# A change to a kernel

A Trainium2 kernel in raw Bass. Each change is traced through the code before it is run; then its result is given, and at the end why.

## The inputs

From the reference program:

~~~python
D_MODEL = 1024
BATCH = 1
SEQ = 512
DEPTH = 1
DEC_BATCH = 8
DEC_SEQ = 1
PAST_LEN = 512
PAGE_SIZE = 128
HEAD_DIM = 64
HEADS_PER_GROUP = 4
DIL_GROUPS = ((128, 1), (512, 4), (2048, 16))
N_ATT_GROUPS = len(DIL_GROUPS)
ATT_WIDTH = N_ATT_GROUPS * HEADS_PER_GROUP * HEAD_DIM
ATT_OUT = HEADS_PER_GROUP * HEAD_DIM
QBLOCK = 128
POOL_WINDOWS = (2, 4, 8, 16)
N_POOL_GROUPS = len(POOL_WINDOWS)
POOL_WIDTH = D_MODEL // 2
POOL_GROUP = POOL_WIDTH // N_POOL_GROUPS
POOL_BUF = max(POOL_WINDOWS) - 1
SSM_WIDTH = D_MODEL // 2
SSM_GROUP_CH = 16
SSM_GROUPS = SSM_WIDTH // SSM_GROUP_CH
SSM_STATE = 64
N_BRANCH = 3
IN_COLS = 3 * ATT_WIDTH + POOL_WIDTH + SSM_WIDTH + N_BRANCH * D_MODEL
SPLIT_POINTS = (ATT_WIDTH, 2 * ATT_WIDTH, 3 * ATT_WIDTH,
                3 * ATT_WIDTH + POOL_WIDTH, 3 * ATT_WIDTH + POOL_WIDTH + SSM_WIDTH)
D_FF = ((8 * D_MODEL + 3 * 256 - 1) // (3 * 256)) * 256
ALPHA = (2 * DEPTH) ** 0.25
BETA = (8 * DEPTH) ** -0.25
LN_EPS = 1e-5
~~~

The reference program's inputs, by name, type and shape:

~~~text
x_prompt: float32 [1, 512, 1024]
x_sample: float32 [8, 1, 1024]
cache_k_w128: float32 [1, 8, 128, 4, 64]
cache_v_w128: float32 [1, 8, 128, 4, 64]
cache_k_w512: float32 [1, 8, 512, 4, 64]
cache_v_w512: float32 [1, 8, 512, 4, 64]
cache_k_w2048: float32 [1, 8, 512, 4, 64]
cache_v_w2048: float32 [1, 8, 512, 4, 64]
state_pool: float32 [1, 8, 15, 512]
state_ssm_re: float32 [1, 8, 32, 64]
state_ssm_im: float32 [1, 8, 32, 64]
w_in: float32 [1, 1024, 6400]
pool_w: float32 [1, 4, 128, 128]
pool_scale: float32 [1, 512]
ssm_lambda_re: float32 [1, 32, 64]
ssm_lambda_im: float32 [1, 32, 64]
ssm_b_re: float32 [1, 32, 64, 16]
ssm_b_im: float32 [1, 32, 64, 16]
ssm_c_re: float32 [1, 32, 16, 64]
ssm_c_im: float32 [1, 32, 16, 64]
ssm_d: float32 [1, 512]
ssm_log_step: float32 [1, 32]
ssm_w_glu: float32 [1, 512, 512]
w_br_att: float32 [1, 256, 1024]
w_br_pool: float32 [1, 512, 1024]
w_br_ssm: float32 [1, 512, 1024]
w_out: float32 [1, 1024, 1024]
ln1_g: float32 [1, 1024]
ln1_b: float32 [1, 1024]
ffn_w_gate: float32 [1, 1024, 2816]
ffn_w_up: float32 [1, 1024, 2816]
ffn_w_down: float32 [1, 2816, 1024]
ln2_g: float32 [1, 1024]
ln2_b: float32 [1, 1024]
~~~

## The kernel

This version passes the check below. Parts that the changes do not touch are left out, as marked.

~~~python
import math
from contextlib import ExitStack
import numpy as np
import concourse.bass as bass
from concourse import mybir
F32 = mybir.dt.float32
F32R = mybir.dt.float32r
I32 = mybir.dt.int32
ALU = mybir.AluOpType
ACT = mybir.ActivationFunctionType
AX = mybir.AxisListType
P = 128
D = 1024
SEQ, DEC = 512, 8
T = SEQ + DEC
HALF = T // 2
KD = D // P
FF = 2816
KF = FF // P
ATT = 768
N_GROUPS, HEADS, E = 3, 4, 64
# ... lines 22 to 28 left out
NT = SEQ // P
CH = 8
NC = SEQ // CH
ALPHA = 2.0 ** 0.25
EPS = 1e-5
BIG = 1e30
# ... lines 35 to 44 stand in the diff
    if PAN_POOLB <= p < PAN_QKV or PAN_GLU <= p < PAN_SSMBR:
# ... lines 46 to 53 stand in the diff
def qkv_panel(p):
    n = p - PAN_QKV
    return (n % 9) // 3, n % 3, n // 9
# ... lines 57 to 65 left out
ATT_STEPS = [(h, i) for h in range(HEADS) for i in reversed(range(NT))]
def keys_of(g, i):
    return [kt for kt in range(NT) if kt <= i and (g or kt >= i - 1)]
def quads_of(n):
    blocks = [(g, kt) for g in range(N_GROUPS) for kt in keys_of(g, ATT_STEPS[n][1])]
# ... lines 71 to 102 left out
    at = slots.index((PAN_DEC + 2, 0))
# ... lines 104 to 111 left out
def build(nc, ins, outs):
    (x_prompt, x_sample, ck128, cv128, ck512, cv512, ck2048, cv2048, state_pool, ssm_re, ssm_im, w_in, pool_w,
     pool_scale, lam_re, lam_im, b_re, b_im, c_re, c_im, ssm_d, log_step, w_glu, w_br_att, w_br_pool,
     w_br_ssm, w_out, ln1_g, ln1_b, w_gate, w_up, w_down, ln2_g, ln2_b) = ins
# ... lines 116 to 121 left out
    with ctx:
        ctx.enter_context(nc.allow_non_contiguous_dma(reason="per-feature vectors: one element per partition"))
        place = [((nc.sbuf_base + 31) // 32) * 32]
        def at(name, shape, dt, offset=None):
            size = 4 * int(np.prod(shape[1:]))
            where = place[0] if offset is None else offset
            if offset is None:
                place[0] += (size + 31) // 32 * 32
            return nc.alloc_sbuf_tensor_at(name, shape, dt, offset=where)
        def region(size):
            where = place[0]
            place[0] += (size + 31) // 32 * 32
            return where
# ... lines 135 to 142 stand in the diff
        tw = at("tw", [P, 2, T], F32)
        ident = at("ident", [P, P], F32)
        ones = at("ones", [P, P], F32)
# ... lines 146 to 152 left out
        small = at("small", [P, 64], F32)
# ... lines 154 to 157 left out
        ln1g, ln1b, ln2g, ln2b = (vecs[:, 8 * n:8 * n + 8] for n in range(4))
# ... lines 159 to 165 left out
        r1, r2, r3 = region(36 * 1024), region(18432), region(16640)
        r_u, r_y, r4 = region(8320), region(8320), region(22784)
# ... lines 168 to 211 left out
        ya_hi = at("ya_hi", [P, 2, T], F32R, r_y)
        ya_lo = at("ya_lo", [P, 2, T], F32R, r_y + 4160)
# ... lines 214 to 217 left out
        sc = at("sc", [P, 2, 1280], F32, r4)
        ptr = at("ptr", [P, 2, 512], F32, r4 + 10240)
        tdi = at("tdi", [P, 512], I32, r4)
        m_hi = at("m_hi", [P, KD, T], F32R, r1)
        m_lo = at("m_lo", [P, KD, T], F32R, r1 + 16640)
# ... lines 223 to 230 stand in the diff
        def rows(a):
            return a.rearrange("p (h t) -> p h t", h=2)
        sems = {}
        def sem(name):
            if name not in sems:
                sems[name] = ctx.enter_context(nc.semaphore(name))
            return sems[name]
        raw_full = [sem(f"raw_full{n}") for n in range(RAW)]
        hi_done, lo_done = sem("hi_done"), sem("lo_done")
        panel_done = sem("panel_done")
        drained = [sem(f"drained{n}") for n in range(4)]
# ... lines 242 to 246 left out
        v_bra, v_brp, v_brs = w_view(w_br_att), w_view(w_br_pool), w_view(w_br_ssm)
        v_gate, v_up, v_down = w_view(w_gate), w_view(w_up), w_view(w_down)
        def panel_source(p):
            if p < PAN_POOL:
                return v_in[:, :, COL_SSM + P * p:COL_SSM + P * (p + 1)]
            if p < PAN_POOLG:
                c = COL_POOL + P * (p - PAN_POOL)
                return v_in[:, :, c:c + P]
            if p < PAN_POOLB:
                c = COL_GATE + D + P * (p - PAN_POOLG)
                return v_in[:, :, c:c + P]
            if p < PAN_QKV:
                return v_brp[:, :, P * (p - PAN_POOLB):P * (p - PAN_POOLB + 1)]
            if p < PAN_GLU:
                kind, g, hc = qkv_panel(p)
                c = (0, COL_K, COL_V)[kind] + 256 * g + P * hc
                return v_in[:, :, c:c + P]
# ... lines 264 to 270 stand in the diff
            return v_brs[:, :, c:c + P] if p % 2 else v_in[:, :, COL_GATE + 2 * D + c:COL_GATE + 2 * D + c + P]
# ... lines 272 to 281 stand in the diff
                sent[name] = sent.get(name, 0) + 16
                sp.dma_start(dst, src).then_inc(sem(name), 16)
            for p in range(RAW):
                load(p, p, panel_source(p), panel_blocks(p), None)
# ... lines 286 to 295 left out
            for dst, src in loads:
                sp.dma_start(dst, src).then_inc(par_in, 16)
# ... lines 298 to 304 left out
            for dst, src in loads:
                sp.dma_start(dst, src).then_inc(vec_in, 16)
            assert len(loads) == N_VEC
            def stack(ct):
                sp.wait_ge(sem("stack_zeros"), ct + 1)
                for q in range(4):
# ... lines 311 to 315 left out
                    sp.dma_start(ust[ct][0:32, q, 1, NC:], u_ssm[r, ct, SEQ:T]).then_inc(sem(f"stacked{ct}"), 16)
            def cache_load(n):
                g, cache = n % 3, (cache_k, cache_v)[n // 3]
                keys, step = (P, DILATION[g]) if g < 2 else (PAST // DILATION[2], DILATION[2])
# ... lines 320 to 326 stand in the diff
                        sp.wait_ge(sem("state_staged"), ct + 1)
                        for n, (prompt, sample) in enumerate(((ssmre_p, ssmre_s), (ssmim_p, ssmim_s))):
                            store(prompt[0, 0].rearrange("(a g) p -> a (g p)", g=2)[4 * ct:4 * ct + 4], st_out[0:4, n, :],
# ... lines 330 to 332 left out
                    if step == "pool_old":
                        sp.wait_ge(sem("pool_staged"), 1)
                        store(pool_p[0, 0], stage_dec[0:PBUF, :], "pool_sent")
                        store(pool_s[0].rearrange("b s c -> (b s) c"), stage_dec[PBUF:PBUF + DEC, :], "pool_sent")
                    if step[0] in ("v_tokens", "k_tokens"):
                        name, hc, i = step
                        sp.wait_ge(sem(name), NT * hc + i + 1)
                        c = slice(P * hc, P * hc + P)
                        for g in range(N_GROUPS):
                            if g or i == NT - 1:
                                dst = (vp, kp)[name == "k_tokens"][g][0, 0].rearrange("t h e -> t (h e)")
# ... lines 344 to 346 left out
                if p == 10:
                    sp.wait_ge(drained[0], 2)
                    sp.wait_ge(drained[1], 2)
# ... lines 350 to 355 left out
                if p == PAN_DEC + 6:
                    sp.wait_ge(sem("o_split"), len(ATT_STEPS))
                    for n in range(5):
                        cache_load(n)
                if p == PAN_DEC + 8:
                    sp.wait_ge(sem("reps_done"), 3)
                    for g in range(N_GROUPS):
                        store(ks[g][0].rearrange("b s h e -> b (s h e)"), reps[1][0:32:4, g, :], "reps_sent")
                        store(vs[g][0].rearrange("b s h e -> b (s h e)"), reps[2][0:32:4, g, :], "reps_sent")
                if p == PAN_DEC + 10:
                    sp.wait_ge(sem("cache_scored"), 1)
                    cache_load(5)
# ... lines 368 to 373 stand in the diff
            with sp.Fori(0, KD) as i:
                k0 = 0
                for j, blocks in enumerate(DOWN_K):
# ... lines 377 to 387 stand in the diff
        def _(pool):
            count = [0]
            def link(ins):
                count[0] += 1
                ins.then_inc(sem("pool_seq"), 1)
                pool.wait_ge(sem("pool_seq"), count[0])
            def lo(slot, raw_slot, blocks, n):
                pool.wait_ge(hi_done, n + 1)
                nc.gpsimd.tensor_tensor(w_lo[:, slot, 0:blocks * P], raw[:, raw_slot, 0:blocks * P],
                                        w_hi[:, slot, 0:blocks * P].bitcast(F32), ALU.subtract).then_inc(lo_done, 1)
            nc.gpsimd.memset(ones[:, :], 1.0).then_inc(consts, 1)
# ... lines 399 to 427 left out
            for p in range(2, PAN_OUT):
                lo(p % RING, p % RAW, panel_blocks(p), p)
# ... lines 430 to 449 stand in the diff
                            ins = mm(ps[:, 2 * out_pair + h, 0:HALF], w, x[:, k0 + k, HALF * h:HALF * (h + 1)],
                                     start=(first and k == 0 and m == 0), stop=(last and k == blocks - 1 and m == 2))
                    if inner is not None:
                        if k == blocks - 1:
# ... lines 454 to 459 stand in the diff
                if p >= 2:
                    pe.wait_ge(drained[p % 2], p // 2)
                multiply(p % RING, panel_blocks(p), hi, lo, p % 2, inner=p)
            pe.wait_ge(consts, 2)
            for c in range(KD):
                if c == 0:
                    pe.wait_ge(x_in, 16 * (NT + 1))
# ... lines 467 to 641 left out
            def scores(n, g):
                h, i = ATT_STEPS[n]
                r = slice(64 * (h % 2), 64 * (h % 2) + 64)
                if n % 8 == 0 and g == 0:
                    pe.wait_ge(sem("k_tokens"), NT * (n // 8 + 1))
# ... lines 647 to 681 left out
                if name in todo:
                    todo[name](*args)
# ... lines 684 to 753 stand in the diff
            def hi(slot, raw_slot, blocks, n, turn, used=None):
                act.wait_ge(raw_full[raw_slot], turn)
                if used is not None:
                    act.wait_ge(panel_done, used)
                A(w_hi[:, slot, 0:blocks * P], raw[:, raw_slot, 0:blocks * P], ACT.Copy).then_inc(hi_done, 1)
            def hi_static(p):
                if p < PAN_END:
                    hi(p % RING, p % RAW, panel_blocks(p), p, 16 * (p // RAW + 1), p - RING + 1 if p >= RING else None)
# ... lines 762 to 766 left out
            for c in range(KD):
                act.wait_ge(sem("x_turned"), c + 1)
                A(x_hi[:, c, 0:SEQ], ps[:, 4 + c % 4, :], ACT.Copy).then_inc(sem("x_high"), 1)
            act.wait_ge(sem("x_turned"), KD + 1)
            A(x_hi[:, :, SEQ:T], ps[:, 0, 0:DEC * KD].rearrange("p (c b) -> p c b", b=DEC), ACT.Copy).then_inc(sem("x_high"), 1)
# ... lines 772 to 776 left out
            def evacuate(p):
                if p >= PAN_ATTB or PAN_POOLB <= p < PAN_QKV:
                    return
                act.wait_ge(panel_done, p + 1)
                b = 2 * (p % 2)
                if p < PAN_POOL:
# ... lines 783 to 787 left out
                    A(u_ssm[:, p, SEQ:T], ps[:, b + 1, 252:260], ACT.Copy).then_inc(drained[p % 2], 1)
                elif p < PAN_POOLG:
                    A(rows(upool[:, p - PAN_POOL, 16:16 + T]), pair(p % 2), ACT.Copy).then_inc(drained[p % 2], 1)
                elif p < PAN_POOLB:
                    A(rows(z[:, p - PAN_POOLG, :]), pair(p % 2), ACT.Tanh, scale=0.5).then_inc(drained[p % 2], 1)
                elif p >= PAN_ATTG:
# ... lines 794 to 797 left out
                    A(rows(tga[:, p - PAN_ATTG, :]), pair(p % 2), ACT.Tanh, scale=0.5).then_inc(drained[p % 2], 1)
# ... lines 799 to 805 left out
                elif p < PAN_GLU:
# ... lines 807 to 812 left out
                    dst = (q_t[:, hc, g, :], k_t[:, hc, g, :], v_t[:, g, :])[kind]
# ... lines 814 to 883 left out
            def decode_softmax():
                act.wait_ge(sem("s32_done"), 1)
                A(sc32[:, 0:291], sc32[:, 0:291], ACT.Exp, bias=small[0:32, 1:2], scale=0.125,
                  accum_out=small[0:32, 2:3]).then_inc(sem("e32_done"), 1)
                act.wait_ge(sem("p_turned"), 1)
                A(pt32[:, 0:2, :], ps[:, 5, 0:64].rearrange("p (g c) -> p g c", g=2), ACT.Copy)
                A(pt32[0:32, 2, :], ps[0:32, 5, 64:96], ACT.Copy).then_inc(sem("p_copied"), 1)
# ... lines 891 to 896 left out
            def exp(n):
                act.wait_ge(sem("max_done"), n + 1)
                cols = P * sum(len(quad) for quad in quads_of(n))
                A(sc[:, n % 2, 0:cols], sc[:, n % 2, 0:cols], ACT.Exp, bias=small[:, 8 + n % 2:9 + n % 2], scale=0.125,
                  accum_out=small[:, 10 + n % 2:11 + n % 2]).then_inc(sem("exp_done"), 1)
            def probs(n, m):
# ... lines 903 to 905 left out
                if m < len(quads):
# ... lines 907 to 910 left out
                    A(ptr[:, turned % 2, 0:P * k], ps[:, 7, 0:P * k], ACT.Copy).then_inc(sem("pt_copied"), 1)
                else:
                    act.wait_ge(sem("pt_used"), turned)
                    r = slice(64 * (h % 2), 64 * (h % 2) + 64)
                    A(ya_hi[r, h // 2, P * i:P * i + P], ps[r, 6, 0:P], ACT.Copy).then_inc(sem("o_high"), 1)
# ... lines 916 to 927 left out
            for p in range(PAN_OUT):
                hi_static(p + LOOK)
                for k in range(panel_blocks(p)):
                    for step in INNER.get((p, k), []):
# ... lines 932 to 964 stand in the diff
                        q = PAN_FF + j + LOOK
                        hi(q % RING, q % RAW, 8, None, i * 32 + 16 * (q // RAW + 1), i * 4 + (q - RING + 1))
                    else:
                        hi_static(looks + j + LOOK)
                    act.wait_ge(panel_done, i * 4 + (PAN_FF + j + 1))
# ... lines 970 to 995 stand in the diff
            count = [0]
            told = {}
            def link(ins):
                count[0] += 1
                ins.then_inc(sem("dve_seq"), 1)
                dve.wait_ge(sem("dve_seq"), count[0])
            def tell(ins, name):
                told[name] = told.get(name, 0) + 1
                ins.then_inc(sem(name), 1)
                dve.wait_ge(sem(name), told[name])
# ... lines 1006 to 1026 left out
            def turn_params():
# ... lines 1028 to 1030 left out
                for n in range(2):
                    src = ps[:, 5 + n, :].rearrange("p (a g h) -> p a g h", g=2, h=16)
# ... lines 1033 to 1045 left out
            def params():
# ... lines 1047 to 1050 left out
                def stt(out, a, s, b, o1, o2):
                    link(V.scalar_tensor_tensor(v(out), v(a), s, v(b), o1, o2))
# ... lines 1053 to 1226 left out
            def pool_diff():
                dve.wait_ge(sem("pool_turned"), 1)
                for g, w in enumerate(POOL_W):
                    src = upool[:, g, 0:16 + SEQ]
                    n, size = 1, SEQ + 16
                    bufs = wide
                    cur, turn = src, 0
                    while n < w:
                        out = bufs[turn]
                        link(V.tensor_tensor(out[:, 2 * n - 1:size], cur[:, 2 * n - 1:size], cur[:, n - 1:size - n], ALU.add))
                        cur, turn, n = out, 1 - turn, 2 * n
# ... lines 1238 to 1316 left out
            def bias():
# ... lines 1318 to 1352 left out
            def branch(p):
                dve.wait_ge(panel_done, p + 1)
                if p < PAN_QKV:
                    n = p - PAN_POOLB
                    V.scalar_tensor_tensor(rows(z[:, n, :]), rows(z[:, n, :]), 1.0, pair(p % 2), ALU.add, ALU.mult
                                           ).then_inc(drained[p % 2], 1)
                elif p < PAN_ATTG:
                    n = (p - PAN_SSMBR) // 2
# ... lines 1361 to 1371 stand in the diff
                                           ALU.subtract).then_inc(sem("m_split"), 1)
            def glu(p):
                n = p - PAN_GLU
                dve.wait_ge(drained[p % 2], p // 2 + 1)
# ... lines 1376 to 1391 left out
            for step in AFTER[-1]:
                run(step)
            for p in range(PAN_OUT):
# ... lines 1395 to 1402 stand in the diff
                    run(step)
                if p == PAN_SSMBR - 1:
# ... lines 1405 to 1458 stand in the diff
        'ssm_lambda_re', 'ssm_lambda_im', 'ssm_b_re', 'ssm_b_im', 'ssm_c_re', 'ssm_c_im', 'ssm_d', 'ssm_log_step',
        'ssm_w_glu', 'w_br_att', 'w_br_pool', 'w_br_ssm', 'w_out', 'ln1_g', 'ln1_b', 'ffn_w_gate', 'ffn_w_up',
        'ffn_w_down', 'ln2_g', 'ln2_b']
_OUTS = ([(1, SEQ, D), (DEC, 1, D)] + [(1, 1, min(w, SEQ), HEADS, E) for w in WINDOWS for _ in range(2)]
# ... lines 1463 to 1469 left out
    arrays, ins, outs = {}, [], []
# ... lines 1471 to 1479 left out
~~~

## The check

Each version is built for the chip and then run in the instruction-level simulator with its race detector on. The run must end, and the outputs must be finite and agree with the reference within bounds. A version can fail by a data race, a semaphore race, a deadlock, NaN or inf, wrong values, a read of memory that it has not written, or a refusal by the build. The simulator fills memory that was never written with NaN and refuses most reads of bytes that still belong to an earlier tile.

## Change 1, to the kernel above

~~~diff
--- before.py
+++ after.py
@@ -35,10 +35,12 @@
 ROUND = 1.5 * 2.0 ** 23
 SLOPE = [[2.0 ** (-8.0 * (4 * g + h + 1) / 12) for h in range(HEADS)] for g in range(N_GROUPS)]
 PAN_SSM, PAN_POOL, PAN_POOLG, PAN_POOLB, PAN_QKV = 0, 4, 8, 16, 24
-PAN_GLU, PAN_SSMBR, PAN_ATTG, PAN_ATTB, PAN_OUT = 42, 46, 62, 70, 78
-PAN_FF, PAN_DOWN, PAN_END = 86, 130, 162
+PAN_GLU, PAN_SSMBR, PAN_ATTG, PAN_ATTB, PAN_OUT = 42, 46, 62, 70, 72
+PAN_FF, PAN_DOWN, PAN_END = 80, 124, 156
+OUT_ATTB, OUT_OUT, OUT_FF = PAN_ATTB, PAN_ATTB + 8, PAN_ATTB + 16
 DOWN_K = (6, 6, 5, 5)
 RAW, RING = 2, 4
+POOL_ADDS = (1, 3)
 SP_LAG = 8
 LOOK = 3
 def panel_blocks(p):
@@ -46,8 +48,6 @@
         return 4
     if PAN_SSMBR <= p < PAN_ATTG:
         return 8 if p % 2 == 0 else 4
-    if PAN_ATTB <= p < PAN_OUT:
-        return 2
     if p >= PAN_DOWN:
         return DOWN_K[(p - PAN_DOWN) % 4]
     return 8
@@ -135,8 +135,9 @@
         raw = at("raw", [P, RAW, 1024], F32)
         w_hi = at("w_hi", [P, RING, 1024], F32R)
         w_lo = at("w_lo", [P, RING, 1024], F32R)
-        x_hi = at("x_hi", [P, KD, T], F32R)
-        x_lo = at("x_lo", [P, KD, T], F32R)
+        r_xhi, r_xlo = region(4 * KD * T), region(4 * KD * T)
+        x_hi = at("x_hi", [P, KD, T], F32R, r_xhi)
+        x_lo = at("x_lo", [P, KD, T], F32R, r_xlo)
         r_z = region(4 * KD * T)
         z = at("z", [P, KD, T], F32, r_z)
         tg = at("tg", [P, 2, T], F32)
@@ -223,8 +224,15 @@
         assert r1 + 33280 <= r2
         f_hi = at("f_hi", [P, KF, T], F32R, r1)
         f_lo = at("f_lo", [P, KF, T], F32R, r1 + 45760)
-        ytok = [at(f"ytok{n}", [P, D], F32, r1 + 4096 * n) for n in range(2)]
-        assert r1 + 91520 <= r4 + 22784
+        (L_SHIFT, L_ACC, L_ACCQ, L_SQ, L_RSTD, L_OFF, L_MEAN) = (0, 1, 2, 3, 5, 6, 7)
+        lnr = at("lnr", [P, 8, T], F32, r2)
+        ztok = at("ztok", [P, NT, D], F32, r_xhi)
+        zdec = at("zdec", [DEC, D], F32, r_xlo)
+        gb = at("gb", [P, 2, D], F32, r1 + 91520)
+        stats = at("stats", [P, NT + 1, KD, 6], F32, r1 + 91520 + 8192)
+        mv = at("mv", [P, NT + 1, 2], F32, r1 + 91520 + 8192 + 960)
+        rn = at("rn", [P, 2, NT + 1], F32, r1 + 91520 + 8192 + 1024)
+        assert r1 + 91520 + 9280 <= r4 + 22784
         ps = ctx.enter_context(nc.psum_tensor("ps", [P, 8, 512], F32))
         def pair(n):
             return ps[:, 2 * n:2 * n + 2, 0:HALF]
@@ -264,7 +272,7 @@
             if p < PAN_SSMBR:
                 return v_glu[:, :, P * (p - PAN_GLU):P * (p - PAN_GLU + 1)]
             if p >= PAN_ATTB:
-                return v_bra[:, :, P * (p - PAN_ATTB):P * (p - PAN_ATTB + 1)]
+                return v_bra[:, :, 512 * (p - PAN_ATTB):512 * (p - PAN_ATTB + 1)]
             if p >= PAN_ATTG:
                 return v_in[:, :, COL_GATE + P * (p - PAN_ATTG):COL_GATE + P * (p - PAN_ATTG + 1)]
             c = (p - PAN_SSMBR) // 2 * P
@@ -272,10 +280,10 @@
         block = ctx.enter_context(nc.Block())
         @block.sync
         def _(sp):
-            def load(p, slot, src, blocks, wait):
+            def load(p, slot, src, blocks, wait, rows_of=None):
                 if wait is not None:
                     sp.wait_ge(lo_done, wait)
-                dst = raw[:, slot, 0:blocks * P].rearrange("p (k n) -> p k n", k=blocks)
+                dst = raw[:, slot, 0:blocks * P].rearrange("p (k n) -> p k n", k=rows_of or blocks)
                 sp.dma_start(dst, src).then_inc(raw_full[slot], 16)
             sent = {}
             def store(dst, src, name):
@@ -320,7 +328,7 @@
                 src = cache[g][0].rearrange("b (r s) h e -> r s b (h e)", s=step)[:, 0]
                 sp.dma_start(cbuf[n][0:keys, :, :], src).then_inc(sem(f"cache_in{n}"), 16)
             for p in range(RAW, PAN_OUT):
-                load(p, p % RAW, panel_source(p), panel_blocks(p), p - RAW + 1)
+                load(p, p % RAW, panel_source(p), panel_blocks(p), p - RAW + 1, 2 if p >= PAN_ATTB else None)
                 for step in AFTER.get(p - SP_LAG, []) + [x for k in range(8) for x in INNER.get((p - SP_LAG, k), [])]:
                     if step[0] == "ssm_out":
                         ct = step[1]
@@ -368,6 +376,10 @@
             with sp.Fori(0, KD // 2) as i:
                 for j in range(2):
                     load(None, j, v_out[:, :, bass.ds(i * (2 * P) + P * j, P)], 8, i * 2 + (PAN_OUT + j - RAW + 1))
+            sp.wait_ge(sem("decode_done"), 1)
+            sp.wait_ge(sem("reps_sent"), 16 * 2 * N_GROUPS)
+            for n, vec in enumerate((ln2_g, ln2_b)):
+                sp.dma_start(gb[:, n, :], vec[0].unsqueeze(0).broadcast_to([P, D])).then_inc(sem("gb_in"), 16)
             with sp.Fori(0, KF) as i:
                 for j, view in enumerate((v_gate, v_up)):
                     load(None, j, view[:, :, bass.ds(i * P, P)], 8, i * 2 + (PAN_FF + j - RAW + 1))
@@ -377,11 +389,14 @@
                     load(None, j % 2, v_down[:, k0:k0 + blocks, bass.ds(i * P, P)], blocks, i * 4 + (PAN_DOWN + j - RAW + 1))
                     k0 += blocks
             for i in range(NT + 1):
-                sp.wait_ge(sem("y_staged"), i + 1)
+                if i in POOL_ADDS:
+                    sp.wait_ge(sem("y_added_pool"), POOL_ADDS.index(i) + 1)
+                else:
+                    sp.wait_ge(sem("y_added"), len([n for n in range(i + 1) if n not in POOL_ADDS]))
                 if i < NT:
-                    store(y_p[0, P * i:P * i + P, :], ytok[i % 2][:, :], f"y_sent{i}")
+                    store(y_p[0, P * i:P * i + P, :], ztok[:, i, :], f"y_sent{i}")
                 else:
-                    store(y_s.rearrange("b s d -> (b s) d"), ytok[i % 2][0:DEC, :], f"y_sent{i}")
+                    store(y_s.rearrange("b s d -> (b s) d"), zdec[:, :], f"y_sent{i}")
             for name, value in sent.items():
                 sp.wait_ge(sem(name), value)
         @block.gpsimd
@@ -430,20 +445,33 @@
                 for step in AFTER.get(p - 4, []):
                     if step == "bias":
                         bias_tables()
-            with pool.Fori(0, (KD + 2 * KF) // 4) as i:
+            for p in range(PAN_OUT, PAN_FF + LOOK):
+                lo(p % RING, p % RAW, 8, p)
+            for c in range(KD):
+                pool.wait_ge(sem("x1_high"), c + 1)
+                nc.gpsimd.tensor_tensor(x_lo[:, c, :], z[:, c, :], x_hi[:, c, :].bitcast(F32), ALU.subtract
+                                        ).then_inc(sem("x1_split"), 1)
+            lo(LOOK % RING, LOOK % RAW, 8, PAN_FF + LOOK)
+            with pool.Fori(0, KF // 2 - 1) as i:
                 for j in range(4):
-                    lo((PAN_OUT + j) % RING, j % RAW, 8, i * 4 + (PAN_OUT + j))
+                    lo((PAN_FF + j) % RING, j % RAW, 8, i * 4 + (PAN_FF + 4 + j))
             with pool.Fori(0, KD) as i:
                 for j in range(4):
                     lo((PAN_DOWN + j) % RING, j % RAW, DOWN_K[j], i * 4 + (PAN_DOWN + j))
+            for n, t in enumerate(POOL_ADDS):
+                pool.wait_ge(sem("y_scaled"), t + 1)
+                nc.gpsimd.tensor_tensor(ztok[:, t, :], ztok[:, t, :], gb[:, 1, :], ALU.add).then_inc(sem("y_added_pool"), 1)
         @block.tensor
         def _(pe):
             mm = nc.tensor.matmul
             def tr(out, in_):
                 n = in_.partition_size()
                 return nc.tensor.transpose(out, in_, ident[0:n, 0:n])
-            def multiply(slot, blocks, hi, lo, out_pair, k0=0, first=True, last=True, inner=None):
+            def multiply(slot, blocks, hi, lo, out_pair, k0=0, first=True, last=True, inner=None,
+                         ready=None, middle=None):
                 for k in range(blocks):
+                    if ready is not None:
+                        pe.wait_ge(ready, k + 1)
                     wh, wl = (w[:, slot, P * k:P * k + P] for w in (w_hi, w_lo))
                     for m, (w, x) in enumerate(((wh, hi), (wh, lo), (wl, hi))):
                         for h in range(2):
@@ -454,6 +482,8 @@
                             ins.then_inc(panel_done, 1)
                         for step in INNER.get((inner, k), []):
                             run(step)
+                    if middle is not None and k == 4:
+                        middle()
                 return ins
             def panel(p, hi, lo, wait=True):
                 pe.wait_ge(lo_done, p + 1)
@@ -684,70 +714,88 @@
             for step in AFTER[-1]:
                 run(step)
             pe.wait_ge(sem("x_split"), KD + 1)
-            for p in range(PAN_OUT):
+            for p in range(PAN_ATTB):
                 if p == PAN_POOLB:
                     pe.wait_ge(sem("pool_split"), 4)
                 if p == PAN_GLU:
                     pe.wait_ge(sem("gelu_split_done"), 4)
                 if p == PAN_SSMBR + 1:
                     pe.wait_ge(sem("ys_split"), 4)
-                if p == PAN_ATTB:
-                    pe.wait_ge(sem("decode_done"), 1)
                 rows_of = (x_hi, x_lo)
                 if PAN_POOLB <= p < PAN_QKV:
                     rows_of = (yp_hi, yp_lo)
                 if PAN_GLU <= p < PAN_SSMBR or (PAN_SSMBR <= p < PAN_ATTG and p % 2):
                     rows_of = (ys_hi, ys_lo)
-                if PAN_ATTB <= p:
-                    rows_of = (ya_hi, ya_lo)
                 panel(p, *rows_of)
                 for step in AFTER.get(p, []):
                     run(step)
-            pe.wait_ge(sem("m_split"), KD)
-            with pe.Fori(0, KD // 4) as i:
-                for j in range(4):
-                    pe.wait_ge(lo_done, i * 4 + (PAN_OUT + j + 1))
-                    pe.wait_ge(drained[j % 2], i * 2 + (PAN_OUT + j) // 2)
-                    multiply((PAN_OUT + j) % RING, 8, m_hi, m_lo, j % 2).then_inc(panel_done, 1)
-            def norm_sums(n):
-                for c in range(KD):
-                    pe.wait_ge(sem("z_done"), KD * n + c + 1)
-                    for h in range(2):
-                        ins = mm(ps[:, 4 + h, 0:HALF], ones[:, :], z[:, c, HALF * h:HALF * (h + 1)],
-                                 start=c == 0, stop=c == KD - 1)
-                ins.then_inc(sem("sum_done"), 1)
-                for c in range(KD):
-                    pe.wait_ge(sem("squared"), KD * n + c + 1)
-                    for h in range(2):
-                        ins = mm(ps[:, 6 + h, 0:HALF], ones[:, :], tg[:, c % 2, HALF * h:HALF * (h + 1)],
-                                 start=c == 0, stop=c == KD - 1)
-                    ins.then_inc(sem("square_summed"), 1)
-            norm_sums(0)
-            pe.wait_ge(sem("x1_split"), KD)
+            pe.wait_ge(sem("decode_done"), 1)
+            for p in range(PAN_ATTB, PAN_OUT):
+                pe.wait_ge(lo_done, p + 1)
+                for o in range(4):
+                    n = OUT_ATTB + 4 * (p - PAN_ATTB) + o
+                    pe.wait_ge(drained[n % 2], n // 2)
+                    for k in range(2):
+                        wh, wl = (w[:, p % RING, 512 * k + P * o:512 * k + P * o + P] for w in (w_hi, w_lo))
+                        for m, (w, x) in enumerate(((wh, ya_hi), (wh, ya_lo), (wl, ya_hi))):
+                            for h in range(2):
+                                ins = mm(ps[:, 2 * (n % 2) + h, 0:HALF], w, x[:, k, HALF * h:HALF * (h + 1)],
+                                         start=k == 0 and m == 0, stop=k == 1 and m == 2)
+                    ins.then_inc(sem("att_out") if o < 3 else panel_done, 1)
+            def row_sum(n, row, start, stop):
+                for h in range(2):
+                    ins = mm(ps[:, 4 + 2 * n + h, 0:HALF], ones[:, :], row[:, HALF * h:HALF * (h + 1)], start=start, stop=stop)
+                return ins
+            def shift_sum():
+                pe.wait_ge(sem("four_summed"), 1)
+                row_sum(0, lnr[:, L_ACC, :], True, True).then_inc(sem("shift_formed"), 1)
+            for c in range(KD):
+                p, n = PAN_OUT + c, OUT_OUT + c
+                pe.wait_ge(lo_done, p + 1)
+                pe.wait_ge(drained[n % 2], n // 2)
+                multiply(p % RING, 8, m_hi, m_lo, n % 2, ready=sem("m_split") if c == 0 else None,
+                         middle=shift_sum if c == 4 else None).then_inc(panel_done, 1)
+            pe.wait_ge(sem("shift_read"), 1)
+            pe.wait_ge(sem("seven_summed"), 1)
+            row_sum(0, lnr[:, L_ACC, :], True, False)
+            row_sum(1, lnr[:, L_ACCQ, :], True, False)
+            pe.wait_ge(sem("centred"), KD)
+            row_sum(0, z[:, KD - 1, :], False, True).then_inc(sem("sum_done"), 1)
+            pe.wait_ge(sem("squared"), KD)
+            row_sum(1, lnr[:, L_SQ + 1, :], False, True).then_inc(sem("square_summed"), 1)
             with pe.Fori(0, KF // 2) as i:
                 for j in range(4):
                     pe.wait_ge(lo_done, i * 4 + (PAN_FF + j + 1))
-                    pe.wait_ge(drained[j], i * 1 + (PAN_FF // 2 if j < 2 else 0))
-                    multiply((PAN_FF + j) % RING, 8, x_hi, x_lo, j).then_inc(panel_done, 1)
+                    if j < 2:
+                        pe.wait_ge(drained[j], i * 1 + OUT_FF // 2)
+                    else:
+                        pe.wait_ge(drained[j], i * 1 + 1)
+                    multiply((PAN_FF + j) % RING, 8, x_hi, x_lo, j, ready=sem("x1_split") if j == 0 else None
+                             ).then_inc(panel_done, 1)
             pe.wait_ge(sem("f_split"), KF)
-            with pe.Fori(0, KD // 2) as i:
+            def turn(o, output, free):
+                pe.wait_ge(sem("z_done"), output)
+                pe.wait_ge(drained[2 + o], free)
+                for i in range(NT):
+                    tr(ps[:, 4 + 2 * o, P * i:P * i + P], tw[:, o, P * i:P * i + P])
+                tr(ps[0:DEC, 5 + 2 * o, 0:P], tw[:, o, SEQ:T]).then_inc(sem("z_turned"), 1)
+            def down_turn(i, first):
                 for o in range(2):
                     k0 = 0
                     for j, blocks in enumerate(DOWN_K):
                         pe.wait_ge(lo_done, i * 8 + (PAN_DOWN + 4 * o + j + 1))
                         if j == 0:
-                            pe.wait_ge(drained[o], i * 1 + (PAN_FF // 2 + KF // 2))
+                            pe.wait_ge(drained[o], i * 1 + (OUT_FF // 2 + KF // 2))
                         multiply((PAN_DOWN + j) % RING, blocks, f_hi, f_lo, o, k0, j == 0, j == 3).then_inc(panel_done, 1)
                         k0 += blocks
-            norm_sums(1)
-            for i in range(NT + 1):
-                n = P if i < NT else DEC
-                if i >= 4:
-                    pe.wait_ge(sem("y_staged"), i - 3)
-                for c in range(KD):
-                    pe.wait_ge(sem("y_done"), c + 1)
-                    ins = tr(ps[0:n, 2 * (i % 4) + c // 4, P * (c % 4):P * (c % 4) + P], z[:, c, P * i:P * i + n])
-                ins.then_inc(sem("y_turned"), 1)
+                        if j == 0 and o == 1:
+                            turn(0, i * 2 + 1, i * 1 + (FF_READS + KF // 2))
+                        if j == 0 and o == 0 and not first:
+                            turn(1, i * 2, i * 1 + (FF_READS + KF // 2 - 1))
+            down_turn(0, True)
+            with pe.Fori(1, KD // 2) as i:
+                down_turn(i, False)
+            turn(1, KD, FF_READS + KF // 2 + KD // 2 - 1)
         @block.scalar
         def _(act):
             A = nc.scalar.activation
@@ -932,33 +980,43 @@
                         run(step)
                 evacuate(p)
                 if p >= PAN_ATTB:
-                    act.wait_ge(sem("m_summed"), p - PAN_ATTB + 1)
-                    A(m_hi[:, p - PAN_ATTB, :], z[:, p - PAN_ATTB, :], ACT.Copy, scale=0.5).then_inc(sem("m_high"), 1)
+                    for n in range(4 * (p - PAN_ATTB), 4 * (p - PAN_ATTB) + 4):
+                        act.wait_ge(sem("m_summed"), n + 1)
+                        A(m_hi[:, n, :], z[:, n, :], ACT.Copy, scale=0.5).then_inc(sem("m_high"), 1)
                 for step in AFTER.get(p, []):
                     run(step)
                 if p == PAN_SSMBR - 1:
                     for ct in range(4):
                         act.wait_ge(sem("glu_used"), 4)
                         high_rows(ys_hi, ct, 0.25).then_inc(sem("ys_high"), 1)
-            with act.Fori(0, KD // 4) as i:
-                for j in range(4):
-                    q = PAN_OUT + j + LOOK
-                    hi(q % RING, q % RAW, 8, None, i * 32 + 16 * (q // RAW + 1), i * 4 + (q - RING + 1))
-            def norm(n):
-                g_v, b_v = ((ln1g, ln1b), (ln2g, ln2b))[n]
-                for c in range(KD):
-                    act.wait_ge(sem("centred"), KD * n + c + 1)
-                    if c >= 2:
-                        act.wait_ge(sem("square_summed"), KD * n + c - 1)
-                    A(tg[:, c % 2, :], z[:, c, :], ACT.Square).then_inc(sem("squared"), 1)
-                act.wait_ge(sem("var_done"), n + 1)
-                A(tw[:, 1, :], tw[:, 0, :], ACT.Sqrt).then_inc(sem("std_done"), 1)
-                for c in range(KD):
-                    act.wait_ge(sem("scaled"), KD * n + c + 1)
-                    if n == 0:
-                        A(x_hi[:, c, :], z[:, c, :], ACT.Identity, bias=b_v[:, c:c + 1],
-                          scale=g_v[:, c:c + 1]).then_inc(sem("x1_high"), 1)
-            norm(0)
+            def square(c):
+                act.wait_ge(sem("centred"), c + 1)
+                if c >= 2:
+                    act.wait_ge(sem("square_used"), c - 1)
+                A(lnr[:, L_SQ + c % 2, :], z[:, c, :], ACT.Square).then_inc(sem("squared"), 1)
+            for c in range(KD):
+                hi_static(PAN_OUT + c + LOOK)
+                if c == 4:
+                    for n in range(4):
+                        square(n)
+                if c > 4:
+                    square(c - 1)
+            square(KD - 1)
+            act.wait_ge(sem("var_done"), 1)
+            A(lnr[:, L_SQ, :], lnr[:, L_RSTD, :], ACT.Sqrt, bias=small[:, 48:49]).then_inc(sem("std_done"), 1)
+            def offset(c):
+                if c == 0:
+                    act.wait_ge(sem("offset_done"), 1)
+                else:
+                    act.wait_ge(sem("x1_full"), c - 1)
+                A(lnr[:, L_SQ + c % 2, :], lnr[:, L_OFF, :], ACT.Identity, bias=ln1b[:, c:c + 1],
+                  scale=ln1g[:, c:c + 1]).then_inc(sem("offset_row"), 1)
+            offset(0)
+            for c in range(KD):
+                if c + 1 < KD:
+                    offset(c + 1)
+                act.wait_ge(sem("x1_full"), c + 1)
+                A(x_hi[:, c, :], z[:, c, :], ACT.Copy).then_inc(sem("x1_high"), 1)
             def ff_turn(i, looks):
                 for j in range(4):
                     if looks is None:
@@ -970,26 +1028,39 @@
                     if j % 2 == 0:
                         A(rows(tg[:, j // 2, :]), pair(j), ACT.Tanh, scale=0.5).then_inc(sem("f_tanh"), 1)
                     else:
-                        act.wait_ge(drained[j], i * 1 + ((PAN_FF // 2 if j == 1 else 0) + 1))
+                        act.wait_ge(drained[j], i * 1 + ((OUT_FF // 2 if j == 1 else FF_READS) + 1))
                         A(f_hi[:, bass.ds(i * 2 + j // 2, 1), :], tw[:, bass.ds(j // 2, 1), :], ACT.Copy,
                           scale=0.5).then_inc(sem("f_high"), 1)
             with act.Fori(0, KF // 2 - 1) as i:
                 ff_turn(i, None)
             ff_turn(KF // 2 - 1, PAN_DOWN - 4)
-            with act.Fori(0, KD - 1) as i:
-                for j in range(4):
-                    q = PAN_DOWN + j + LOOK
-                    hi(q % RING, q % RAW, panel_blocks(q), None, i * 32 + 16 * (q // RAW + 1), i * 4 + (q - RING + 1))
-            for j in range(4):
-                hi_static(PAN_END - 4 + j + LOOK)
-            norm(1)
-            for i in range(NT + 1):
-                n = P if i < NT else DEC
-                act.wait_ge(sem("y_turned"), i + 1)
-                if i >= 2:
-                    act.wait_ge(sem(f"y_sent{i - 2}"), 16)
-                A(ytok[i % 2][0:n, :].rearrange("p (h c) -> p h c", h=2), ps[0:n, 2 * (i % 4):2 * (i % 4) + 2, :],
-                  ACT.Copy).then_inc(sem("y_staged"), 1)
+            def to_rows(o, output):
+                act.wait_ge(sem("z_turned"), output)
+                c = bass.ds(output * P - P, P)
+                A(ztok[:, :, c], ps[:, 4 + 2 * o, :].rearrange("p (t c) -> p t c", t=NT), ACT.Copy)
+                A(zdec[:, c], ps[0:DEC, 5 + 2 * o, 0:P], ACT.Copy).then_inc(drained[2 + o], 1)
+            def down_turn(i, first, looks):
+                for j in range(8):
+                    if looks is None:
+                        q = PAN_DOWN + j + LOOK
+                        hi(q % RING, q % RAW, panel_blocks(q), None, i * 64 + 16 * (q // RAW + 1), i * 8 + (q - RING + 1))
+                    else:
+                        hi_static(looks + j + LOOK)
+                    if j == 5:
+                        to_rows(0, i * 2 + 1)
+                    if j == 1 and not first:
+                        to_rows(1, i * 2)
+            down_turn(0, True, PAN_DOWN)
+            with act.Fori(1, KD // 2 - 1) as i:
+                down_turn(i, False, None)
+            down_turn(KD // 2 - 1, False, PAN_END - 8)
+            to_rows(1, KD)
+            act.wait_ge(sem("var2_done"), 1)
+            A(rn[:, 0, :], mv[:, :, 1], ACT.Sqrt, bias=small[:, 48:49]).then_inc(sem("std2_done"), 1)
+            act.wait_ge(sem("rstd2_done"), 1)
+            for t in range(NT + 1):
+                row, n = (ztok[:, t, :], P) if t < NT else (zdec[:, :], DEC)
+                A(row, row, ACT.Identity, bias=rn[0:n, 1, t:t + 1], scale=rn[0:n, 0, t:t + 1]).then_inc(sem("y_normed"), 1)
         @block.vector
         def _(dve):
             V = nc.vector
@@ -1361,11 +1432,16 @@
                     dve.wait_ge(drained[0], p // 2 + 1)
                     link(V.scalar_tensor_tensor(rows(tw[:, 0, :]), rows(tg[:, n % 2, :]), 1.0, pair(1), ALU.add, ALU.mult))
                     V.tensor_tensor(z[:, n, :], z[:, n, :], tw[:, 0, :], ALU.add).then_inc(drained[1], 1)
-                else:
-                    n, b = p - PAN_ATTB, p % 2
+            def att_branch(p):
+                for n in range(4 * (p - PAN_ATTB), 4 * (p - PAN_ATTB) + 4):
+                    b, v = n % 2, OUT_ATTB + n
+                    if n % 4 < 3:
+                        dve.wait_ge(sem("att_out"), 3 * (p - PAN_ATTB) + n % 4 + 1)
+                    else:
+                        dve.wait_ge(panel_done, p + 1)
                     V.scalar_tensor_tensor(rows(tw[:, b, :]), rows(tga[:, n, :]), 1.0, pair(b), ALU.add, ALU.mult
                                            ).then_inc(drained[b], 1)
-                    dve.wait_ge(drained[b], p // 2 + 1)
+                    dve.wait_ge(drained[b], v // 2 + 1)
                     tell(V.tensor_tensor(z[:, n, :], z[:, n, :], tw[:, b, :], ALU.add), "m_summed")
                     dve.wait_ge(sem("m_high"), n + 1)
                     V.scalar_tensor_tensor(m_lo[:, n, :], z[:, n, :], 0.5, m_hi[:, n, :].bitcast(F32), ALU.mult,
@@ -1395,8 +1471,10 @@
                 for k in range(panel_blocks(p)):
                     for step in INNER.get((p, k), []):
                         run(step)
-                if PAN_POOLB <= p < PAN_QKV or (PAN_SSMBR <= p < PAN_ATTG and p % 2) or p >= PAN_ATTB:
+                if PAN_POOLB <= p < PAN_QKV or (PAN_SSMBR <= p < PAN_ATTG and p % 2):
                     branch(p)
+                if p >= PAN_ATTB:
+                    att_branch(p)
                 if PAN_GLU <= p < PAN_SSMBR:
                     glu(p)
                 for step in AFTER.get(p, []):
@@ -1405,54 +1483,114 @@
                     for ct in range(4):
                         dve.wait_ge(sem("ys_high"), ct + 1)
                         low_rows(ys_lo, ys_hi, ct, 0.25, "ys_split")
-            def residual(i, j, p_ready, per, base_drained, dest_base):
-                c = bass.ds(i * per + j, 1)
-                dve.wait_ge(panel_done, p_ready)
-                b = j % 2
-                V.scalar_tensor_tensor(rows(tw[:, b, :]), x_hi[:, c, :].bitcast(F32).rearrange("p o (h t) -> p (o h) t", h=2),
-                                       ALPHA, pair(b), ALU.mult, ALU.add).then_inc(drained[b], 1)
-                dve.wait_ge(drained[b], base_drained)
-                V.scalar_tensor_tensor(z[:, c, :], x_lo[:, c, :].bitcast(F32), ALPHA, tw[:, b:b + 1, :], ALU.mult, ALU.add
-                                       ).then_inc(sem("z_done"), 1)
-            with dve.Fori(0, KD // 4) as i:
-                for j in range(4):
-                    residual(i, j, i * 4 + (PAN_OUT + j + 1), 4, i * 2 + ((PAN_OUT + j) // 2 + 1), 0)
-            def norm(n):
-                g_v, b_v = ((ln1g, ln1b), (ln2g, ln2b))[n]
-                dve.wait_ge(sem("sum_done"), n + 1)
-                link(V.tensor_scalar(rows(tw[:, 0, :]), pair(2), 1.0 / D, None, ALU.mult))
-                for c in range(KD):
-                    tell(V.tensor_tensor(z[:, c, :], z[:, c, :], tw[:, 0, :], ALU.subtract), "centred")
-                dve.wait_ge(sem("square_summed"), KD * (n + 1))
-                tell(V.tensor_scalar(rows(tw[:, 0, :]), pair(3), 1.0 / D, EPS, ALU.mult, ALU.add), "var_done")
-                dve.wait_ge(sem("std_done"), n + 1)
-                link(V.reciprocal(tw[:, 0, :], tw[:, 1, :]))
-                for c in range(KD):
-                    tell(V.tensor_tensor(z[:, c, :], z[:, c, :], tw[:, 0, :], ALU.mult), "scaled")
-                    if n == 0:
-                        link(V.tensor_scalar(tw[:, 1, :], z[:, c, :], g_v[:, c:c + 1], b_v[:, c:c + 1], ALU.mult, ALU.add))
-                        dve.wait_ge(sem("x1_high"), c + 1)
-                        tell(V.tensor_tensor(x_lo[:, c, :], tw[:, 1, :], x_hi[:, c, :].bitcast(F32), ALU.subtract), "x1_split")
-                    else:
-                        tell(V.tensor_scalar(z[:, c, :], z[:, c, :], g_v[:, c:c + 1], b_v[:, c:c + 1], ALU.mult, ALU.add),
-                             "y_done")
-            norm(0)
+            stt = V.scalar_tensor_tensor
+            acc, accq, shift = lnr[:, L_ACC, :], lnr[:, L_ACCQ, :], lnr[:, L_SHIFT, :]
+            def add_square(c):
+                dve.wait_ge(sem("squared"), c + 1)
+                sq = lnr[:, L_SQ + c % 2, :]
+                if c == 0:
+                    tell(V.tensor_copy(accq, sq), "square_used")
+                else:
+                    tell(V.tensor_tensor(accq, accq, sq, ALU.add), "square_used")
+            V.memset(small[:, 48:49], EPS)
+            for c in range(KD):
+                p, b = PAN_OUT + c, (OUT_OUT + c) % 2
+                x_c = [x[:, c, :].bitcast(F32) for x in (x_hi, x_lo)]
+                if c < 4:
+                    if c == 0:
+                        dve.wait_ge(sem("m_high"), KD)
+                    link(V.tensor_tensor(z[:, c, :], x_c[0], x_c[1], ALU.add))
+                    dve.wait_ge(panel_done, p + 1)
+                    stt(rows(z[:, c, :]), rows(z[:, c, :]), ALPHA, pair(b), ALU.mult, ALU.add).then_inc(drained[b], 1)
+                    dve.wait_ge(drained[b], (OUT_OUT + c) // 2 + 1)
+                    if c == 1:
+                        link(V.tensor_tensor(acc, z[:, 0, :], z[:, 1, :], ALU.add))
+                    elif c == 2:
+                        link(V.tensor_tensor(acc, acc, z[:, c, :], ALU.add))
+                    elif c == 3:
+                        tell(V.tensor_tensor(acc, acc, z[:, c, :], ALU.add), "four_summed")
+                        dve.wait_ge(sem("shift_formed"), 1)
+                        tell(V.tensor_scalar(rows(shift), pair(2), 1.0 / (4 * P), None, ALU.mult), "shift_read")
+                        for n in range(4):
+                            tell(V.tensor_tensor(z[:, n, :], z[:, n, :], shift, ALU.subtract), "centred")
+                        link(stt(acc, shift, -4.0, acc, ALU.mult, ALU.add))
+                        for n in range(4):
+                            add_square(n)
+                else:
+                    link(V.tensor_tensor(z[:, c, :], x_c[0], x_c[1], ALU.add))
+                    link(stt(z[:, c, :], z[:, c, :], ALPHA, shift, ALU.mult, ALU.subtract))
+                    dve.wait_ge(panel_done, p + 1)
+                    tell(V.tensor_tensor(rows(z[:, c, :]), rows(z[:, c, :]), pair(b), ALU.add), "centred")
+                    V.tensor_copy(small[:, 49:50], small[:, 48:49]).then_inc(drained[b], 1)
+                    if c < KD - 1:
+                        link(V.tensor_tensor(acc, acc, z[:, c, :], ALU.add))
+                        add_square(c)
+                    if c == KD - 2:
+                        tell(V.tensor_copy(small[:, 49:50], small[:, 48:49]), "seven_summed")
+            mean, rstd, off = (lnr[:, n, :] for n in (L_MEAN, L_RSTD, L_OFF))
+            dve.wait_ge(sem("sum_done"), 1)
+            link(V.tensor_scalar(rows(mean), pair(2), 1.0 / D, None, ALU.mult))
+            link(V.tensor_tensor(off, mean, mean, ALU.mult))
+            dve.wait_ge(sem("square_summed"), 1)
+            tell(stt(rows(rstd), pair(3), 1.0 / D, rows(off), ALU.mult, ALU.subtract), "var_done")
+            for n in (2, 3):
+                V.tensor_copy(small[:, 49:50], small[:, 48:49]).then_inc(drained[n], 1)
+            dve.wait_ge(sem("std_done"), 1)
+            link(V.reciprocal(rstd, lnr[:, L_SQ, :]))
+            tell(stt(off, mean, -1.0, rstd, ALU.mult, ALU.mult), "offset_done")
+            for c in range(KD):
+                link(stt(z[:, c, :], z[:, c, :], ln1g[:, c:c + 1], rstd, ALU.mult, ALU.mult))
+                dve.wait_ge(sem("offset_row"), c + 1)
+                tell(V.tensor_tensor(z[:, c, :], z[:, c, :], lnr[:, L_SQ + c % 2, :], ALU.add), "x1_full")
             with dve.Fori(0, KF // 2) as i:
                 for j in range(2):
                     c = bass.ds(i * 2 + j, 1)
                     dve.wait_ge(sem("f_tanh"), i * 2 + (j + 1))
                     V.scalar_tensor_tensor(rows(tw[:, j, :]), rows(tg[:, j, :]), 1.0, pair(2 * j), ALU.add, ALU.mult
                                            ).then_inc(drained[2 * j], 1)
-                    dve.wait_ge(drained[2 * j], i * 1 + ((PAN_FF // 2 if j == 0 else 0) + 1))
+                    dve.wait_ge(drained[2 * j], i * 1 + ((OUT_FF // 2 if j == 0 else FF_READS) + 1))
                     dve.wait_ge(panel_done, i * 4 + (PAN_FF + 2 * j + 2))
                     V.tensor_tensor(rows(tw[:, j, :]), rows(tw[:, j, :]), pair(2 * j + 1), ALU.mult).then_inc(drained[2 * j + 1], 1)
                     dve.wait_ge(sem("f_high"), i * 2 + (j + 1))
                     V.scalar_tensor_tensor(f_lo[:, c, :], tw[:, j:j + 1, :], 0.5, f_hi[:, c, :].bitcast(F32), ALU.mult,
                                            ALU.subtract).then_inc(sem("f_split"), 1)
-            with dve.Fori(0, KD // 2) as i:
-                for j in range(2):
-                    residual(i, j, i * 8 + (PAN_DOWN + 4 * j + 4), 2, i * 1 + (PAN_FF // 2 + KF // 2 + 1), 0)
-            norm(1)
+            def statistics(o, output, read):
+                dve.wait_ge(drained[2 + o], read)
+                for t in range(NT + 1):
+                    row, n = (ztok[:, t, :], P) if t < NT else (zdec[:, :], DEC)
+                    V.bn_stats(stats[0:n, t, bass.ds(output - 1, 1), :], row[:, bass.ds(output * P - P, P)])
+            def down_turn(i, first):
+                for o in range(2):
+                    if o == 1:
+                        statistics(0, i * 2 + 1, i * 1 + (FF_READS + KF // 2 + 1))
+                    elif not first:
+                        statistics(1, i * 2, i * 1 + (FF_READS + KF // 2))
+                    dve.wait_ge(panel_done, i * 8 + (PAN_DOWN + 4 * o + 4))
+                    V.scalar_tensor_tensor(rows(tw[:, o, :]), z[:, bass.ds(i * 2 + o, 1), :].rearrange("p o (h t) -> p (o h) t", h=2),
+                                           ALPHA, pair(o), ALU.mult, ALU.add).then_inc(drained[o], 1)
+                    dve.wait_ge(drained[o], i * 1 + (OUT_FF // 2 + KF // 2 + 1))
+                    V.tensor_copy(small[:, 49:50], small[:, 48:49]).then_inc(sem("z_done"), 1)
+            V.memset(mv[:, :, :], 0.0)
+            down_turn(0, True)
+            with dve.Fori(1, KD // 2) as i:
+                down_turn(i, False)
+            statistics(1, KD, FF_READS + KF // 2 + KD // 2)
+            link(V.tensor_copy(small[:, 49:50], small[:, 48:49]))
+            for t in range(NT + 1):
+                n = P if t < NT else DEC
+                ins = V.bn_aggr(mv[0:n, t, :], stats[0:n, t, :, :])
+            tell(ins, "var2_done")
+            dve.wait_ge(sem("std2_done"), 1)
+            link(V.reciprocal(rn[:, 0, :], rn[:, 0, :]))
+            tell(V.scalar_tensor_tensor(rn[:, 1, :], mv[:, :, 0], -1.0, rn[:, 0, :], ALU.mult, ALU.mult), "rstd2_done")
+            dve.wait_ge(sem("gb_in"), 32)
+            for t in range(NT + 1):
+                row, n = (ztok[:, t, :], P) if t < NT else (zdec[:, :], DEC)
+                dve.wait_ge(sem("y_normed"), t + 1)
+                tell(V.tensor_tensor(row, row, gb[0:n, 0, :], ALU.mult), "y_scaled")
+                if t not in POOL_ADDS:
+                    tell(V.tensor_tensor(row, row, gb[0:n, 1, :], ALU.add), "y_added")
+FF_READS = 1
 N_PAR, N_VEC = 11, 8
 _INS = ['x_prompt', 'x_sample', 'cache_k_w128', 'cache_v_w128', 'cache_k_w512', 'cache_v_w512', 'cache_k_w2048',
         'cache_v_w2048', 'state_pool', 'state_ssm_re', 'state_ssm_im', 'w_in', 'pool_w', 'pool_scale',
~~~

### Trace

1. Hunks in order.
 - Constants: ATTB shrinks to panels 70–71, OUT 72–79, FF 80–123, DOWN 124–155. OUT_ATTB/OUT_OUT/OUT_FF = 70/78/86 number PSUM turns.
 - `panel_blocks`: ATTB is 8.
 - Memory: x_hi/x_lo at r_xhi/r_xlo; `ztok`, `zdec` over them; `lnr` at r2; `gb`, `stats`, `mv`, `rn` at r1+91520; `ytok` removed.
 - SP: two wide w_br_att loads, `gb_in` loads, new store waits.
 - Pool: OUT lows, x_lo, FF/DOWN lows, two final adds.
 - PE: four outputs per ATTB panel, `row_sum` in banks 4–7, transposes `turn` inside the down loop.
 - ACT: squares, offset rows, `to_rows`, final normalisation.
 - DVE: `att_branch`, shifted LN1, `statistics`, LN2.

2. Bytes. From r1: r2 +36864, r3 +55296, r_u +71936, r_y +80256, r4 +88576, end +111360. f_lo ends at 45760+45760 = 91520, where gb starts. gb 8192, stats 5·8·6·4 = 960, mv 40 at +960, rn 40 at +1024: the end, 100800, is inside. lnr is 16640 of r2's 18432, and m_lo ends at 33280, below r2. ztok is 16384 of 16640; zdec is 4096. Space fits.

3. ATTB weights. `rows_of` 2 gives raw as [P,2,512], matching the 512 columns of v_bra. PE slices `512 * k + P * o`, k 0–1, o 0–3. Outputs n = 70..77 wait `drained[n % 2], n // 2`: 35 for 70, 36 for 72. `att_branch` waits att_out 1,2,3 then panel_done 71; second panel 4,5,6 then 72. ACT supplies m_high for each m_summed. Consistent.

4. Does dropping AFTER/INNER on PE for panels 70–71 lose a step? The schedule lines are left out. PE waited `decode_done` before panel 70 earlier too, so decode steps lie before it. SP's loop now ends at 71 and its steps at p−8 = 63; the PAN_DEC value is not printed. No printed line puts a step beyond.

5. Ring counts. ACT gives hi 75..82 in OUT, 83..122 in ten FF turns, 123..126 in the last, 127..134 in the first down turn, 135..150 in the Fori (i=1: `i * 64`, four loads per raw slot), 151..155 last. Pool gives 72..82, then x_lo, then 83 (slot 3, raw 1), 84..123, 124..155. Each number occurs once and slots agree mod 4. hi(83) waits panel_done 80, all OUT panels, and needs no x_lo; PE panel 80 needs lo_done 81 and x1_split. No cycle.

6. LN1 interlock. At c=3 DVE tells four_summed and waits shift_formed; PE forms it inside panel 76 at k=4. Panel 76 needs hi(76), issued at ACT c=1. ACT at c=4 issues hi(79), waiting panel_done 76 (panel 75), then square(0..3), which wait centred 1..4. square(2) waits square_used 1, given by add_square(0). At c=5, hi(80) waits panel 76, then square(4) meets centred 5. At c=7, hi(82) needs panel 78, whose drain wait 42 comes from c=4. It proceeds.

7. Is `acc` rewritten while PE reads it? `link(stt(acc, shift, -4.0, acc...` follows the shift_formed wait. PE restarts banks 4–5 only after shift_read. Sum: four values minus four shifts, plus z4..z6, plus z7 by `row_sum(0, z[:, KD - 1, :], False, True)`. Squares: accq of 0..6 plus L_SQ+1, square 7. Only row_sum pieces lie between start and stop in banks 4–7, so first_mm clears nothing live.

8. Old z: c=0 waits m_high KD; DVE's own m_lo reads come earlier, with a wait on a later DVE instruction before each overwrite. For x_hi, DVE's read at c precedes x1_full c+1, after which ACT overwrites it; Pool's x_lo waits x1_high. z·g·rstd + (−mean·rstd·g + b) is the intended normalisation.

9. Row reuse. std goes into row 3 after add_square(6), and reciprocal reads it before offset_done. offset(1) writes row 4, last read by PE under square_summed, which DVE waited on before var_done. offset(c) waits x1_full c−1, after the add of c−2. Closed.

10. Column 48 of small is memset with no increment. Its readers come after later DVE increments; VectorE is strict FIFO, and `link` waits on a later DVE instruction come before every copy of it. ACT's Sqrt follows var_done. Consecutive copies to column 49 write a value nobody uses, in one queue. Other users of columns 48–49 would be in left-out lines.

11. FF counts. drained[0], [1] reach 43 after OUT; PE waits i+43. drained[2], [3] are 1 after LN1's dummy copies, so `i * 1 + 1` holds and 12 is reached after FF. f_hi overwrites lnr only after the panels consumed x1_split, hence after LN1's reads.

12. Down loop. i=0: DVE o=0 gives z_done 1; PE after panel 128 runs turn(0,1) with drained[2] ≥ 12; ACT at j=5 has issued hi(132), which waits panel 128, then reads banks 4–5 and makes drained[2] 13; statistics waits 13. i=1: turn(1,2) with drained[3] ≥ 12, to_rows(1,2), statistics wait 13. Last: turn waits 1+11+3 = 15, statistics 16. Correct.

13. Can DVE overwrite tw[:, o] before its transpose? For o=0 at i, statistics(0) of i−1 waited ACT's evacuation, after z_turned; for o=1, statistics(1) at o=0 of i did the same. Banks 4–7 are separate from the matmul pairs 0–1. The transposes have [128,128] or [128,8] inputs with the full ident.

14. ztok over x_hi: first written after z_turned 1, after all FF matmuls on PE, whose matmuls complete in program order. z keeps x1, so the down residual is right.

15. gb over old sc/ptr: SP waits decode_done and reps_sent 96 = 6 stores × 16. DVE waits gb_in 32, both DMAs. Earlier tenants' addresses are partly unprinted.

16. LN2: each tile gets eight 6-value stats; aggregation follows a linked copy. mv is zeroed, so decode's idle partitions are written before Sqrt reads all 128. y_normed, y_scaled and Pool's adds are chained; SP waits y_added 1,2,3 and y_added_pool 1,2. GpSimd operands are all SBUF, and each DVE operation has at most one PSUM input. The Trainium skill does not say what shape rules the statistics instructions have.

17. Weighing. No printed line yields a fault. The riskiest access is ACT writing ztok over x_hi, closed by `act.wait_ge(sem("z_turned"), output)`. What remains open is the hidden schedule and tenants of r2/r4. The forecast is that it will pass.

Verdict before the run: it passes the check (chance of passing: 74 in 100).

### Result

The version failed with a data race.

~~~text
RaceCondition: Single-core race (core 0)
WRITE(small_65) without proper synchronization with prior op WRITE(small_65) which is DVE instruction #872, but this WRITE is only synchronized with DVE instructions through #871.
Prior Instruction I-9318 : DVE TensorCopy wait:S[var_done]>=1 out=[dt.float32@small_65_set+49:[[64, 128], [1, 1]]] in=[dt.float32@small_65_set+48:[[64, 128], [1, 1]]]  update:S[drained2]++1
Current Instruction I-9319 : DVE TensorCopy out=[dt.float32@small_65_set+49:[[64, 128], [1, 1]]] in=[dt.float32@small_65_set+48:[[64, 128], [1, 1]]]  update:S[drained3]++1
~~~

## Trying a fix

The message names two DVE TensorCopy writes to column 49 of `small`: #872 (I-9318, `drained2`) and the next one (I-9319, `drained3`), which is synchronized only through #871. They are the two passes of `for n in (2, 3)`, added by the change after `tell(..., "var_done")`. That tell covers everything through #871; nothing waits for the first copy before the second rewrites its element. Queue order and an unused value do not excuse the overlap. A repair must put a wait on the first copy's completion between them. Each copy already raises `drained[n]` from 0 to `FF_READS`, so DVE can wait there without another counter or column. The other printed copies are separated: in OUT by later `link` or `tell` waits, in down turns by the `drained[o]` wait, and at the end through z_done, z_turned and drained[3].

~~~diff
--- before.py
+++ after.py
@@ -1536,4 +1536,5 @@
             for n in (2, 3):
                 V.tensor_copy(small[:, 49:50], small[:, 48:49]).then_inc(drained[n], 1)
+                dve.wait_ge(drained[n], FF_READS)
             dve.wait_ge(sem("std_done"), 1)
             link(V.reciprocal(rstd, lnr[:, L_SQ, :]))
~~~

Each dummy copy now completes before DVE goes on, so the second write to column 49 is ordered after the first. Both waits are for 1, the value their own copies supply; the next increments of `drained[2]` and `drained[3]` come in FF, after them. No count or space total moves. The main risk is a later fault in the normalisation, the down loop or an unprinted tenant, which this stop hid. Chance of passing: 70 in 100.

The patched version passed the check.

The pass confirms that a DVE wait between the two copies removes the reported race, and the check found no second fault behind it; the patched version was not run on a chip. It cures the fault by putting real order between the two writes. The wait after the second copy is more order than this pair needs. "A repair must put a wait on the first copy's completion between them" is too strong: dropping the shared scratch write would also do.

## Why change 1 failed

The rule comes from the message: two DVE writes of the same bytes need proper synchronization between them, such as a completed wait, even when the value is the same. Before the change this pair did not exist: the waits on `drained[2]` and `drained[3]` in FF began at 0, so no dummy copy had to raise them.

By the code, a chip would not be harmed: both copies store the same EPS, so either order leaves the same bytes, and the semaphores still count (not run).

The trace in hindsight. Step 10 went wrong. It reached the spot and closed it with "Consecutive copies to column 49 write a value nobody uses, in one queue." An unused value and in-order issue were taken to be enough, though the check is for unordered accesses, whatever the value is worth. "In one queue", like "VectorE is strict FIFO", is true of queue order but is not a completion wait: the Trainium skill's VectorE page measures stale same-engine reads after a write between two consecutive DVE ops with no semaphore between them.

The printed code showed the answer. `link` and `tell` each end in a `dve.wait_ge`, while the two-trip loop uses a bare `then_inc`. Listing, for each pair of neighbouring copies, the wait between them would have found one pair with none.

Step 17's "No printed line yields a fault" falls with it. The counts recomputed in steps 3, 5, 6, 11 and 12 hold.

To carry over. When a change writes the same bytes again on VectorE, as dummy instructions that merely raise semaphores do, check that a wait or an explicit drain between the two writes covers the completion of the first. It may be a wait on the first write itself or, as with most of the other copies here, on a later compute instruction of that engine. On VectorE, a common queue and an unused value do not satisfy the race check.
